# A change to a kernel

A Trainium2 kernel in Tile. Each change is traced through the code before it is run; then its result is given, and at the end why.

## The inputs

From the reference program:

~~~python
D_MODEL = 1024
BATCH = 1
SEQ = 256
DEPTH = 2
GRID_W = 64
CTX_LEN = 256
QBLOCK = 128
ROPE_BASE = 10000.0
EPS = 1e-6
RNN_WIDTH = D_MODEL
RNN_BLOCKS = 8
RNN_BLOCK_W = RNN_WIDTH // RNN_BLOCKS
CONV_W = 4
LRU_C = 8.0
MLA_HEADS = 16
MLA_Q_RANK = 3 * D_MODEL // 8
MLA_KV_RANK = D_MODEL // 4
MLA_NOPE = 64
MLA_ROPE = 32
MLA_V = 64
MLA_SCALE = (MLA_NOPE + MLA_ROPE) ** -0.5
DIFF_HEADS = 8
DIFF_HD = 64
DIFF_V = 2 * DIFF_HD
DIFF_SCALE = DIFF_HD ** -0.5
FFN_HIDDEN = -(-8 * D_MODEL // (3 * 256)) * 256
N_BRANCH = 3
IN_SPLITS = (RNN_WIDTH, RNN_WIDTH, MLA_Q_RANK, MLA_KV_RANK, MLA_ROPE,
             DIFF_HEADS * 2 * DIFF_HD, DIFF_HEADS * 2 * DIFF_HD, DIFF_HEADS * DIFF_V,
             N_BRANCH * D_MODEL)
IN_COLS = sum(IN_SPLITS)
kernel_name = "hybrid_rglru_mla_diffattn_dit_prefix"
~~~

The reference program's inputs, by name, type and shape:

~~~text
x: float32 [1, 256, 1024]
c: float32 [1, 1024]
ctx: float32 [1, 256, 1024]
c_ctx: float32 [1024]
w_mod: float32 [2, 1024, 6144]
b_mod: float32 [2, 6144]
norm1_g: float32 [2, 1024]
norm2_g: float32 [2, 1024]
w_in: float32 [2, 1024, 8864]
conv_w: float32 [2, 4, 1024]
conv_b: float32 [2, 1024]
lru_wa: float32 [2, 2, 8, 128, 128]
lru_ba: float32 [2, 2, 1024]
lru_wi: float32 [2, 2, 8, 128, 128]
lru_bi: float32 [2, 2, 1024]
lru_lambda: float32 [2, 2, 1024]
mla_qn_g: float32 [2, 384]
mla_w_uq: float32 [2, 384, 1536]
mla_kvn_g: float32 [2, 256]
mla_w_ukv: float32 [2, 256, 2048]
mla_q_g: float32 [2, 96]
mla_k_g: float32 [2, 96]
diff_q_g: float32 [2, 64]
diff_k_g: float32 [2, 64]
diff_lambda: float32 [2, 4, 64]
diff_subln_g: float32 [2, 128]
w_br_a: float32 [2, 1024, 1024]
w_br_b: float32 [2, 1024, 1024]
w_br_c: float32 [2, 1024, 1024]
w_out: float32 [2, 1024, 1024]
w_ffn_in: float32 [2, 1024, 5632]
w_ffn_out: float32 [2, 2816, 1024]
~~~

## The kernel

This version passes the check below. Parts that the changes do not touch are left out, as marked.

~~~python
import math
from collections import deque
from contextlib import ExitStack
import concourse.bass as bass
import concourse.tile as tile
from concourse import mybir
from concourse.masks import make_identity
from concourse._compat import with_exitstack
F32 = mybir.dt.float32
F32R = mybir.dt.float32r
I32 = mybir.dt.int32
AF = mybir.ActivationFunctionType
ALU = mybir.AluOpType
AX = mybir.AxisListType
PSUM = bass.MemoryType.PSUM
P = 128
D = 1024
KT = 8
SEQ = 256
CTX = 256
T = SEQ + CTX
LAYERS = 2
HID = 2816
FT = HID // P
GRID_W = 64
EPS = 1e-6
N1, N2, CW, CB, BA, BI, LA, QN, KVN, SUB, GQ, GK, BM = 0, 8, 16, 48, 56, 72, 88, 104, 107, 109, 110, 111, 112
NPRM = 160
RQ, RK, RDQ, RDK = 0, 32, 64, 128
NROW = 192
W_RX, W_RG, W_MG, W_DQ, W_DK, W_DV, W_BA, W_BB, W_BC, W_OUT, W_G, W_U = 0, 4, 8, 20, 24, 28, 32, 36, 40, 44, 48, 59
NPAIR = 70
@with_exitstack
def tile_hybrid(ctx: ExitStack, tc: tile.TileContext, xt, cvec, prm, row, dlam, rope, wmod, wfm, wcq, wckv, wuq, wukv, wlru, wfo, out):
    nc = tc.nc
    V = nc.vector
    A = nc.scalar
    G = nc.gpsimd
    const = ctx.enter_context(tc.tile_pool(name="const", bufs=1))
    lay = ctx.enter_context(tc.tile_pool(name="lay", bufs=1))
    sm = ctx.enter_context(tc.tile_pool(name="sm", bufs=4))
    big = ctx.enter_context(tc.tile_pool(name="big", bufs=5))
    wp = ctx.enter_context(tc.tile_pool(name="wp", bufs=3))
    dram = ctx.enter_context(tc.tile_pool(name="dram", bufs=1, space=bass.MemoryType.DRAM))
    x = big.tile([P, KT, T], F32, tag="big", name="x0")
    for t in range(0, KT, 2):
        nc.sync.dma_start(x[:, t:t + 2, :], xt[:, t:t + 2, :])
    cv = const.tile([P, KT, 2], F32, name="cv")
    nc.sync.dma_start(cv, cvec)
    prmt, modt = [], []
    for l in range(LAYERS):
        pt_ = const.tile([P, NPRM], F32, name=f"prm{l}")
        nc.sync.dma_start(pt_, prm[l])
        prmt.append(pt_)
        modt.append(const.tile([P, 6, 2, KT], F32, name=f"mod{l}"))
    ident = const.tile([P, P], F32, name="ident")
    make_identity(nc, ident)
    ones = const.tile([P, P], F32, name="ones")
    V.memset(ones, 1.0)
    eps1 = const.tile([P, 1], F32, name="eps1")
    V.memset(eps1, EPS)
    def f(ap):
        return ap.bitcast(F32)
    def split(dH, dL, src, scale=None):
        if scale is None:
            A.activation(dH, src, AF.Copy)
            V.tensor_tensor(out=dL, in0=src, in1=f(dH), op=ALU.subtract)
        else:
            A.activation(dH, src, AF.Copy, scale=scale)
            V.scalar_tensor_tensor(out=dL, in0=src, scalar=scale, in1=f(dH), op0=ALU.mult, op1=ALU.subtract)
    ready = deque()
    def wload(src, n=1024):
        if ready:
            key, H, L = ready.popleft()
            assert key == str(src)
            return H, L
        st = wp.tile([P, 1024], F32, tag="st", name="st")
        nc.sync.dma_start(st[:, :n], src)
        H = wp.tile([P, 1024], F32R, tag="wh", name="wh")
        L = wp.tile([P, 1024], F32R, tag="wl", name="wl")
        split(H[:, :n], L[:, :n], st[:, :n])
        pace[1] += pace[0]
        while pace[1] >= 1:
            pace[1] -= 1
            slow_step(1)
        return H, L
    def ahead(srcs):
        ready.extend([(str(src), *wload(src, n)) for src, n in srcs])
    slow = deque()
    pace = [0.0, 0.0]
    def slow_step(n):
        while n > 0 and slow:
            try:
                next(slow[0])
                n -= 1
            except StopIteration:
                slow.popleft()
    def mm3(ps, wH, wL, xH, xL, start, stop, skip=False):
        nc.tensor.matmul(ps, wH, xH, start=start, stop=False, skip_group_check=skip)
        nc.tensor.matmul(ps, wH, xL, start=False, stop=False, skip_group_check=skip)
        nc.tensor.matmul(ps, wL, xH, start=False, stop=stop, skip_group_check=skip)
    def rsqrt(ss, scale, eps, n, name, add=None):
        v = sm.tile([P, n], F32, tag="rqv", name=name + "v", bufs=2)
        t = sm.tile([P, n], F32, tag="rqt", name=name + "t", bufs=2)
        y = sm.tile([P, n], F32, tag="rqy", name=name, bufs=8)
        if add is None:
            V.tensor_scalar(out=v, in0=ss, scalar1=scale, scalar2=eps, op0=ALU.mult, op1=ALU.add)
        else:
            V.scalar_tensor_tensor(out=v, in0=ss, scalar=scale, in1=add, op0=ALU.mult, op1=ALU.add)
        V.tensor_scalar(out=y.bitcast(I32), in0=v.bitcast(I32), scalar1=1, scalar2=None, op0=ALU.logical_shift_right)
        V.tensor_scalar(out=y.bitcast(I32), in0=y.bitcast(I32), scalar1=-1, scalar2=0x5F3759DF, op0=ALU.mult, op1=ALU.add)
        for _ in range(3):
            G.tensor_tensor(out=t, in0=y, in1=y, op=ALU.mult)
            G.tensor_tensor(out=t, in0=t, in1=v, op=ALU.mult)
            G.tensor_scalar(out=t, in0=t, scalar1=-0.5, scalar2=1.5, op0=ALU.mult, op1=ALU.add)
            G.tensor_tensor(out=y, in0=y, in1=t, op=ALU.mult)
        return y
    queue = deque()
    credit = [0.0]
    def fill(ns):
        credit[0] += ns
        while credit[0] > 0 and queue:
            try:
                credit[0] -= next(queue[0])
            except StopIteration:
                queue.popleft()
        if not queue:
            credit[0] = 0.0
    def flush():
        while queue:
            fill(1e6)
    def run(gen):
        for _ in gen:
            pass
    def mm_ns(n):
        return n / 2.4 + 2.5
    cth = const.tile([P, KT, 2], F32, name="cth")
    A.activation(cth, cv, AF.Tanh, scale=0.5)
    V.tensor_scalar(out=cv, in0=cv, scalar1=0.5, scalar2=None, op0=ALU.mult)
    cs = const.tile([P, KT, 32], F32, name="cs")
    V.memset(cs, 0.0)
    V.scalar_tensor_tensor(out=cs[:, :, 0:2], in0=cth, scalar=1.0, in1=cv, op0=ALU.add, op1=ALU.mult)
    def mod_vector(l, s, pst_, mst):
        ps = pst_("ps_mod")
        for k in range(KT):
            st = wp.tile([P, 1024], F32, tag="st", name="st")
            nc.sync.dma_start(st, wmod[l, k * P:(k + 1) * P, s * D:(s + 1) * D])
            for g in range(4):
                nc.tensor.matmul(
                    ps[32 * g:32 * g + 32, 0:256], cs[:, k, :], st[:, g * 256:(g + 1) * 256],
                    start=(k == 0), stop=(k == KT - 1), tile_position=(0, 32 * g),
                )
            yield 440
        ms = mst()
        A.activation(ms[:, :256], ps[:, 0:256], AF.Copy)
        pst = pst_("pst")
        for j in range(2):
            nc.tensor.transpose(pst[:, j * P:(j + 1) * P], ms[:, j * P:(j + 1) * P], ident)
        m = modt[l]
        for v in range(2):
            for j in range(2):
                V.tensor_tensor(
                    out=m[:, s, v, :].rearrange("p (g j) -> p g j", j=2)[:, :, j],
                    in0=pst[:, j * P:(j + 1) * P].rearrange("p (g r) -> p g r", r=32)[:, :, v],
                    in1=prmt[l][:, BM + s * KT:BM + (s + 1) * KT].rearrange("p (g j) -> p g j", j=2)[:, :, j],
                    op=ALU.add,
                )
        yield 220
    def halves(TQ):
        return [(0, 0, SEQ)] + ([(1, SEQ, T)] if TQ == T else [])
    def norm_stats(TQ, ps, t_sq):
        held = {}
        def sq(x, t):
            s = t_sq()[:, :TQ]
            A.activation(s, x[:, t, :TQ], AF.Square)
            held[t] = s
            if t % 2 == 1:
                V.tensor_tensor(out=held[t - 1], in0=held[t - 1], in1=held.pop(t), op=ALU.add)
        def total(p):
            nc.tensor.matmul(ps[:, :TQ], ones, held.pop(2 * p), start=(p == 0), stop=(p == KT // 2 - 1))
        return sq, total
    def norm_rstd(TQ, ps, rstd):
        nc.scalar.preload_act_table_set("natural_log_exp_and_others")
        A.activation(rstd[:, :TQ], ps[:, :TQ], AF.Ln, scale=1.0 / D, bias=eps1)
        A.activation(rstd[:, :TQ], rstd[:, :TQ], AF.Exp, scale=-0.5)
    def norm_scale(x, t, TQ, rstd, u):
        V.tensor_tensor(out=u[:, :TQ], in0=x[:, t, :TQ], in1=rstd[:, :TQ], op=ALU.mult)
    def norm_gain(l, TQ, gcol, ssc):
        am = sm.tile([P, 2, KT], F32, tag="am", name="am", bufs=2)
        for v, c0, c1 in halves(TQ):
            V.scalar_tensor_tensor(out=am[:, v, :], in0=modt[l][:, ssc, v, :], scalar=1.0, in1=prmt[l][:, gcol:gcol + KT], op0=ALU.add, op1=ALU.mult)
        return am
    def norm_out(l, t, TQ, am, ssh, u, hH, hL):
        for v, c0, c1 in halves(TQ):
            V.tensor_scalar(out=u[:, c0:c1], in0=u[:, c0:c1], scalar1=am[:, v, t:t + 1], scalar2=modt[l][:, ssh, v, t:t + 1], op0=ALU.mult, op1=ALU.add)
        split(hH[:, t, :TQ], hL[:, t, :TQ], u[:, :TQ])
    def fm_block(l, widx, i):
        return wfm[l, widx + i // 2, i % 2], 1024
    def gemm_fm(l, widx, npair, xH, xL, TQ, ps_, consume, k_first=False):
        for p in range(npair):
            pss = [ps_(f"ps{j}") for j in range(2)]
            for hf in range(2):
                H, L = wload(*fm_block(l, widx, 2 * p + hf))
                H = H.rearrange("p (k n) -> p k n", n=256)
                L = L.rearrange("p (k n) -> p k n", n=256)
                order = [(j, kk) for kk in range(4) for j in range(2)] if k_first and p == 0 else [(j, kk) for j in range(2) for kk in range(4)]
                for i, (j, kk) in enumerate(order):
                    k = hf * 4 + kk
                    mm3(pss[j][:, :TQ], H[:, kk, j * P:(j + 1) * P], L[:, kk, j * P:(j + 1) * P], xH[:, k, :TQ], xL[:, k, :TQ], k == 0, k == KT - 1)
                    if k == KT - 1:
                        consume(2 * p + j, pss[j])
                    if i % 4 == 3:
                        yield 12 * mm_ns(TQ)
    def gemm_tm(l, widx, xH, xL, toks, ps_, consume):
        pss = [ps_(f"pst{i}").rearrange("p (t n) -> p t n", t=2) for i in range(len(toks) // 2)]
        for hf in range(2):
            H, L = wload(wfm[l, widx, hf])
            H = H.rearrange("p (k n) -> p k n", n=256)
            L = L.rearrange("p (k n) -> p k n", n=256)
            for i, tt in enumerate(toks):
                for kk in range(4):
                    k = hf * 4 + kk
                    mm3(pss[i // 2][:, i % 2, :], xH[:, k, tt * P:(tt + 1) * P], xL[:, k, tt * P:(tt + 1) * P], H[:, kk, :], L[:, kk, :], k == 0 and i % 2 == 0, k == KT - 1 and i % 2 == 1, True)
                if hf == 1 and i % 2 == 1:
                    consume(toks[i - 1], pss[i // 2])
                yield 12 * mm_ns(256)
    lam_inits = [0.8 - 0.6 * math.exp(-0.3 * l) for l in range(LAYERS)]
    def layer_params(l, t_tmp):
        pm = prmt[l]
        lam_init = lam_inits[l]
        rw = lay.tile([P, NROW], F32, tag="rw", name="rw")
        nc.sync.dma_start(rw, row[l])
        def lt(shape, name):
            return lay.tile(shape, F32, tag=name, name=name)
# ... lines 235 to 253 left out
        V.tensor_tensor(out=gkk[0:64], in0=pm[0:64, GQ:GQ + 1], in1=pm[0:64, GK:GK + 1], op=ALU.mult)
        gsub = lt([P, 1], "gsub")
        V.tensor_scalar(out=gsub, in0=pm[:, SUB:SUB + 1], scalar1=1.0 - lam_init, scalar2=None, op0=ALU.mult)
# ... lines 257 to 260 left out
        V.tensor_tensor(out=dl, in0=dl, in1=r4[:, :, 1, :], op=ALU.mult)
        dls = lt([P, 2], "dls")
        V.tensor_reduce(out=dls, in_=dl, axis=AX.X, op=ALU.add)
        A.activation(dls, dls, AF.Exp)
        nlam = lt([P, 1], "nlam")
        V.tensor_tensor(out=nlam, in0=dls[:, 1:2], in1=dls[:, 0:1], op=ALU.subtract)
        V.tensor_scalar(out=nlam, in0=nlam, scalar1=lam_init, scalar2=None, op0=ALU.subtract)
        la = pm[:, LA:LA + 16]
        ax = lt([P, 16], "ax")
        V.tensor_scalar(out=ax, in0=la, scalar1=-1.0, scalar2=None, op0=ALU.mult)
        V.tensor_tensor(out=ax, in0=ax, in1=la, op=ALU.max)
        ey = lt([P, 16], "ey")
        A.activation(ey, ax, AF.Exp, scale=-1.0)
        sv = lt([P, 16], "sv")
        V.tensor_scalar(out=sv, in0=ey, scalar1=2.0, scalar2=None, op0=ALU.add)
        V.reciprocal(out=sv, in_=sv)
        V.tensor_tensor(out=sv, in0=sv, in1=ey, op=ALU.mult)
        s2 = lt([P, 16], "s2")
        V.tensor_tensor(out=s2, in0=sv, in1=sv, op=ALU.mult)
# ... lines 280 to 284 left out
        V.tensor_tensor(out=po, in0=po, in1=sv, op=ALU.mult)
        V.tensor_scalar(out=ax, in0=la, scalar1=-1.0, scalar2=0.0, op0=ALU.mult, op1=ALU.max)
        nsp = lt([P, 2, KT], "nsp")
        V.scalar_tensor_tensor(out=nsp.rearrange("p a b -> p (a b)"), in0=po, scalar=2.0, in1=ax, op0=ALU.mult, op1=ALU.add)
        V.tensor_scalar(out=nsp, in0=nsp, scalar1=-4.0, scalar2=None, op0=ALU.mult)
        hb = lt([P, 2, 2, KT], "hb")
        V.tensor_scalar(out=hb.rearrange("p a b c -> p (a b c)"), in0=pm[:, BA:BA + 32], scalar1=0.5, scalar2=None, op0=ALU.mult)
        return rw, tabs, gkk, gsub, nlam, nsp, hb
    xspill = dram.tile([P, KT, T], F32, name="xspill")
    yspill = dram.tile([P, KT, T], F32, name="yspill")
    for l in range(LAYERS):
        last = l == LAYERS - 1
        TQ = SEQ if last else T
        qtoks = [0, 1] if last else [0, 1, 2, 3]
        nq = len(qtoks)
        alltoks = [0, 1, 2, 3]
        pm, md = prmt[l], modt[l]
        with ExitStack() as c1:
            wk = c1.enter_context(tc.tile_pool(name=f"wk{l}", bufs=2, reuse_waits="tile"))
            pp = c1.enter_context(tc.tile_pool(name=f"pp{l}", bufs=1, space=PSUM, reuse_waits="tile"))
            def tmp(tag, bufs, shape=(P, 512), dt=F32, name=None):
                return wk.tile(list(shape), dt, tag=tag, name=name or tag, bufs=bufs)
            def t_tok(name):
                return tmp("tok", 8, (P, 384), name=name)
            def t_qk(name, dt=F32R):
                return tmp("qk", 6, dt=dt, name=name)
            def t_cq(name, dt=F32R):
                return tmp("cq", 10, dt=dt, name=name)
            def t_v(name, dt=F32R):
                return tmp("v", 6, dt=dt, name=name)
            def t_p(name):
                return tmp("p", 4, name=name)
            def t_pt(name, dt=F32R):
                return tmp("pt", 6, dt=dt, name=name)
            def t_sc():
                return tmp("sc", 2, name="scr")
            def ps_mm(name):
                return pp.tile([P, 512], F32, tag="mm", name=name, bufs=3)
            def ps_po(name):
                return pp.tile([P, 512], F32, tag="po", name=name, bufs=1)
            def ps_tr(name):
                return pp.tile([P, 512], F32, tag="tr", name=name, bufs=2)
            def ps_sc(name):
                return pp.tile([P, 512], F32, tag="sc", name=name, bufs=2)
            lr_first = [(wckv[l, c], 576) for c in range(3)]
            if l == 0:
                rw, tabs, gkk, gsub, nlam, nsp, hb = layer_params(0, t_sc)
                ps_n, rstd = ps_po("ps_norm"), t_v("rstd", F32)
                sq, total = norm_stats(T, ps_n, lambda: t_p("sq"))
# ... lines 334 to 340 left out
                for t in range(KT):
                    norm_scale(x, t, T, rstd, x[:, t, :])
                run(mod_vector(0, 0, ps_mm, t_sc))
                run(mod_vector(0, 1, ps_mm, t_sc))
                ahead(lr_first)
                hH = big.tile([P, KT, T], F32R, tag="big", name="hH")
                hL = big.tile([P, KT, T], F32R, tag="big", name="hL")
# ... lines 348 to 350 left out
            oH = big.tile([P, KT, T], F32R, tag="big", name="oH")
            oL = big.tile([P, KT, T], F32R, tag="big", name="oL")
            acc = big.tile([P, KT, T], F32, tag="big", name="acc")
# ... lines 354 to 366 left out
            def softmax_raw(S, sc_ap, dst, total=None):
                st = sm.tile([P, 4], F32, tag="st4", name="st4", bufs=12)
                V.tensor_reduce(out=st[:, 0:1], in_=S, axis=AX.X, op=ALU.max, negate=True)
                V.tensor_tensor(out=st[:, 1:2], in0=st[:, 0:1], in1=sc_ap, op=ALU.mult)
                A.activation(dst, S, AF.Exp, scale=sc_ap, bias=st[:, 1:2], accum_out=st[:, 2:3] if total is None else total)
                if total is None:
                    V.reciprocal(out=st[:, 3:4], in_=st[:, 2:3])
                return st[:, 3:4]
# ... lines 375 to 395 left out
            def pv(vH, vL, pT):
                o = ps_po("po")
                for i, kt in enumerate((2, 3, 0, 1)):
                    pH, pL, n = pT[kt]
                    ks = slice(kt * P, (kt + 1) * P)
                    nc.tensor.matmul(o[:, :n], vH[:, ks], pH, start=(i == 0), stop=False, skip_group_check=True)
                    nc.tensor.matmul(o[:, :n], vH[:, ks], pL, start=False, stop=False, skip_group_check=True)
                    nc.tensor.matmul(o[:, :n], vL[:, ks], pH, start=False, stop=(i == 3), skip_group_check=True)
                return o
            def scores(qH, qL, kH, kL, tt, K):
                S = ps_sc("S")
                k0 = 0 if tt < 2 else SEQ
                n = T - k0
                mm3(S[:, :n], qH[K, tt * P:(tt + 1) * P], qL[K, tt * P:(tt + 1) * P], kH[K, k0:], kL[K, k0:], True, True)
                return S[:, :n]
            krr = lay.tile([P, 4, 32], F32, tag="krr", name="krr")
            sskr = lay.tile([P, 4], F32, tag="sskr", name="sskr")
            def low_rank(wsrc, n, nf, toks, gcol, pss, extra, res):
                nf_c = nf * P
                for c in range(4):
                    H, L = wload(wsrc[l, c], 2 * n)
                    H = H[:, :2 * n].rearrange("p (k n) -> p k n", n=n)
                    L = L[:, :2 * n].rearrange("p (k n) -> p k n", n=n)
# ... lines 419 to 424 left out
                ss = sm.tile([P, 4], F32, tag="lrss", name="lrss", bufs=2)
                us = {}
                for tt in toks:
                    scr = t_sc()
                    A.activation(scr[:, :nf_c], pss[tt][:, :nf_c], AF.Square, accum_out=ss[:, tt:tt + 1])
                    u = t_tok("lru")
                    A.activation(u[:, :n], pss[tt][:, :n], AF.Copy)
# ... lines 432 to 438 left out
                for i in range(nf):
                    pt = ps_tr("lrt")
                    for tt in toks:
                        nc.tensor.transpose(pt[:, tt * P:(tt + 1) * P], us[tt][:, i * P:(i + 1) * P], ident)
                    rH, rL = t_cq("rH"), t_cq("rL")
                    split(rH[:, :nt * P], rL[:, :nt * P], pt[:, :nt * P], scale=pm[:, gcol + i:gcol + i + 1])
                    res.append((rH, rL))
                    yield 4 * 109
            def kr_part(tt, u):
                kr = u[:, 256:288]
                scr = t_sc()
                A.activation(scr[:, :32], kr, AF.Square, accum_out=sskr[:, tt:tt + 1])
                if tt < 2:
                    rope_tm(krr[:, tt, :].unsqueeze(1), kr.unsqueeze(1), tabs["k"], tt, 1, 32)
                else:
                    V.tensor_tensor(out=krr[:, tt, :], in0=kr, in1=rw[:, RK:RK + 32], op=ALU.mult)
            mq, mk, mv, mqk, mpr, mpt = {}, {}, {}, {}, {}, {}
            def mla_uq(g):
                HA, LA_ = wload(wuq[l, g, :, 0:768], 768)
                HB, LB = wload(wuq[l, g, :, 768:1152], 384)
                wq = [(HA[:, 0:384], LA_[:, 0:384]), (HA[:, 384:768], LA_[:, 384:768]), (HB[:, :384], LB[:, :384])]
                ssq = sm.tile([P, 4, 4], F32, tag="ssq", name="ssq", bufs=2)
                qs = {}
                for tt in qtoks:
# ... lines 463 to 465 left out
                    psv = ps[:, :384].rearrange("p (h d) -> p h d", d=96)
                    scr = t_sc()
                    A.activation(scr[:, :384], ps[:, :384], AF.Square)
                    q_ = t_tok("q_")
                    qv = q_.rearrange("p (h d) -> p h d", d=96)
                    A.activation(qv[:, :, 0:64], psv[:, :, 0:64], AF.Copy)
                    if tt < 2:
                        rope_tm(qv[:, :, 64:96], psv[:, :, 64:96], tabs["q"], tt, 4, 32)
                    else:
                        V.tensor_tensor(out=qv[:, :, 64:96], in0=psv[:, :, 64:96], in1=rw[:, RQ:RQ + 32].unsqueeze(1).to_broadcast([P, 4, 32]), op=ALU.mult)
                    V.tensor_reduce(out=ssq[:, tt, :], in_=scr[:, :384].rearrange("p (h d) -> p h d", d=96), axis=AX.X, op=ALU.add)
# ... lines 477 to 480 left out
            def mla_kv(pr):
                H, L = wload(wukv[l, pr // 2].rearrange("p (i n) -> p i n", i=2)[:, pr % 2, :], 512)
                H = H[:, :512].rearrange("p (k n) -> p k n", k=2)
                L = L[:, :512].rearrange("p (k n) -> p k n", k=2)
                vH, vL = t_v("vH"), t_v("vL")
                ssk = sm.tile([P, 4, 2], F32, tag="ssk", name="ssk", bufs=2)
                ks = {}
                for i in range(2):
# ... lines 489 to 492 left out
                    psv = ps.rearrange("p (t h c) -> p t h c", t=2, h=2)
                    scv = t_sc()[:, :256].rearrange("p (t h c) -> p t h c", t=2, h=2)
                    A.activation(scv, psv[:, :, :, 0:64], AF.Square)
                    kt_ = t_tok("kt")
                    kv_ = kt_.rearrange("p (t h d) -> p t h d", t=2, h=2)
# ... lines 498 to 510 left out
            def mla_prep(h):
# ... lines 512 to 520 left out
                kH, kL = t_qk("kH"), t_qk("kL")
                split(kH[:96, :], kL[:96, :], ptk[:96, :], scale=gkk[:96])
                mqk[h] = (qH, qL, kH, kL)
            def mla_sc(h):
                rq = mq[h // 4][1]
                pl, pc = [], []
                for tt in qtoks:
                    S = scores(*mqk[h], tt, slice(0, 96))
                    p_ = pc[0][1] if tt == 3 else t_p("pr")
                    dst = p_[:, :512] if tt < 2 else p_[:, (tt - 2) * 256:(tt - 1) * 256]
                    r = softmax_raw(S, rq[:, tt, h % 4:h % 4 + 1], dst)
                    V.tensor_scalar(out=dst, in0=dst, scalar1=r, scalar2=None, op0=ALU.mult)
                    if tt < 2:
                        pl.append(dst)
                    else:
                        pc.append((dst, p_))
                mpr[h] = (pl, [a for a, _ in pc])
            def mla_pt(h):
                mpt[h] = probs_T(*mpr.pop(h))
            def mla_pv(h):
                o = pv(*mv[h // 2], mpt.pop(h))
                r0 = 64 * (h % 2)
                split(oH[r0:r0 + 64, h // 2, :TQ], oL[r0:r0 + 64, h // 2, :TQ], o[r0:r0 + 64, :TQ])
            def gate_acc(t, ps):
                A.activation(acc[:, t, :TQ], ps[:, :TQ], AF.Tanh, scale=0.5)
            def proj_acc(t, ps):
                V.scalar_tensor_tensor(out=acc[:, t, :TQ], in0=acc[:, t, :TQ], scalar=1.0, in1=ps[:, :TQ], op0=ALU.add, op1=ALU.mult)
# ... lines 548 to 550 left out
            for _ in range(17):
                next(gk)
            gq = low_rank(wcq, 384, 3, qtoks, QN, [ps_sc("lr"), ps_sc("lr")] + ([] if last else [ps_tr("lr"), ps_tr("lr")]), None, cqT)
            for _ in range(4 * nq + 1):
                next(gq)
# ... lines 556 to 582 left out
            def diff_proj(hp):
                def qk_tm(tt0, ps, ss, store, key, ro):
                    scr = t_sc()
                    A.activation(scr, ps.rearrange("p t c -> p (t c)"), AF.Square)
                    for i in range(2):
                        u = t_tok("d" + key)
                        uv = u[:, :256].rearrange("p (h d) -> p h d", d=64)
                        sv_ = ps[:, i, :].rearrange("p (h d) -> p h d", d=64)
                        if tt0 == 0:
                            rope_tm(uv, sv_, tabs[key], i, 4, 64)
                        else:
                            V.tensor_tensor(out=uv, in0=sv_, in1=rw[:, ro:ro + 64].unsqueeze(1).to_broadcast([P, 4, 64]), op=ALU.mult)
                        store[tt0 + i] = u
                    V.tensor_reduce(out=ss[:, tt0:tt0 + 2, :], in_=scr.rearrange("p (t h d) -> p t h d", t=2, d=64), axis=AX.X, op=ALU.add)
                def v_tm(tt0, ps):
                    for hh in range(2):
                        d = [w_[:, tt0 * P:(tt0 + 2) * P].rearrange("p (t c) -> p t c", t=2) for w_ in vv[hh]]
                        split(d[0], d[1], ps[:, :, hh * P:(hh + 1) * P])
                ssq = sm.tile([P, 4, 4], F32, tag="ssq", name="dssq", bufs=2)
                ssk = sm.tile([P, 4, 4], F32, tag="dssk", name="dssk", bufs=2)
                qd, kd = {}, {}
                yield from gemm_tm(l, W_DQ + hp, hH, hL, qtoks, ps_mm, lambda tt0, ps: qk_tm(tt0, ps, ssq, qd, "dq", RDQ))
                rq = rsqrt(ssq[:, :nq, :].rearrange("p a b -> p (a b)"), 1.0, 64 * EPS, nq * 4, "drq")
                drq[hp] = rq.rearrange("p (a b) -> p a b", b=4)
                yield from gemm_tm(l, W_DK + hp, hH, hL, alltoks, ps_mm, lambda tt0, ps: qk_tm(tt0, ps, ssk, kd, "dk", RDK))
                rk = rsqrt(ssk.rearrange("p a b -> p (a b)"), 1.0 / 64, EPS, 16, "drk").rearrange("p (a b) -> p a b", b=4)
                yield 1
                for tt in range(4):
                    uv = kd[tt][:, :256].rearrange("p (h d) -> p h d", d=64)
                    V.tensor_tensor(out=uv, in0=uv, in1=rk[:, tt, :].unsqueeze(2).to_broadcast([P, 4, 64]), op=ALU.mult)
                dq_[hp], dk_[hp] = qd, kd
                yield 1
                vv = [(t_v("dvH"), t_v("dvL")) for _ in range(2)]
                dvv[hp] = vv
                yield from gemm_tm(l, W_DV + hp, hH, hL, alltoks, ps_mm, v_tm)
            def need(hp, d):
                while hp not in d:
                    credit[0] = 0.0
                    fill(1)
            def diff_prep(h):
                hp, hh = divmod(h, 2)
                need(hp, dk_)
                ptk = ps_tr("dtrk")
                for tt in range(4):
                    nc.tensor.transpose(ptk[:, tt * P:(tt + 1) * P], dk_[hp][tt][:, hh * P:(hh + 1) * P], ident)
                kH, kL = t_qk("dkH"), t_qk("dkL")
                split(kH, kL, ptk)
                ptq = ps_tr("dtrq")
                for tt in qtoks:
                    nc.tensor.transpose(ptq[:, tt * P:(tt + 1) * P], dq_[hp][tt][:, hh * P:(hh + 1) * P], ident)
                qH, qL = t_cq("dqH"), t_cq("dqL")
                split(qH[:, :TQ], qL[:, :TQ], ptq[:, :TQ])
                dqk[h] = (qH, qL, kH, kL)
            def diff_sc(h, ns):
                s0 = sm.tile([P, 4], F32, tag="s0", name="s0", bufs=4)
                ds0[h] = s0
                hp, hh = divmod(h, 2)
                qk = dqk.pop(h)
                rq = drq[hp]
                pl, pc = [], []
                for tt in qtoks:
                    p1 = pc[0][1] if tt == 3 else t_p("dp1")
                    sl = slice(0, 512) if tt < 2 else slice((tt - 2) * 256, (tt - 1) * 256)
                    p2 = t_p("dp2")
                    rr = []
                    for m, dst, total in ((0, p1[:, sl], s0[:, tt:tt + 1]), (1, p2[:, sl], None)):
                        S = scores(*qk, tt, slice(64 * m, 64 * m + 64))
                        rr.append(softmax_raw(S, rq[:, tt, 2 * hh + m:2 * hh + m + 1], dst, total))
                    V.scalar_tensor_tensor(out=rr[1], in0=rr[1], scalar=s0[:, tt:tt + 1], in1=nlam, op0=ALU.mult, op1=ALU.mult)
                    V.scalar_tensor_tensor(out=p1[:, sl], in0=p2[:, sl], scalar=rr[1], in1=p1[:, sl], op0=ALU.mult, op1=ALU.add)
                    if tt < 2:
                        pl.append(p1[:, sl])
                    else:
                        pc.append((p1[:, sl], p1))
                    fill(ns)
                dpr[h] = (pl, [a for a, _ in pc])
            def diff_pv(h):
                o = pv(*dvv[h // 2][h % 2], dpt.pop(h))
                u = t_cq("so", F32)
                A.activation(u[:, :TQ], o[:, :TQ], AF.Copy)
                pt = ps_tr("subt")
                for tt in qtoks:
                    nc.tensor.transpose(pt[:, tt * P:(tt + 1) * P], u[:, tt * P:(tt + 1) * P], ident)
                scr = t_sc()
                A.activation(scr[:, :TQ], pt[:, :TQ], AF.Square)
                ss = sm.tile([P, 4], F32, tag="lrss", name="subss", bufs=2)
                V.tensor_reduce(out=ss[:, :nq], in_=scr[:, :TQ].rearrange("p (t d) -> p t d", d=P), axis=AX.X, op=ALU.add)
                s0 = ds0.pop(h)
                V.scalar_tensor_tensor(out=s0[:, :nq], in0=s0[:, :nq], scalar=EPS, in1=s0[:, :nq], op0=ALU.mult, op1=ALU.mult)
                rs = rsqrt(ss[:, :nq], 1.0 / P, None, nq, "subr", add=s0[:, :nq])
                V.tensor_tensor(out=u[:, :TQ].rearrange("p (t d) -> p t d", d=P), in0=pt[:, :TQ].rearrange("p (t d) -> p t d", d=P), in1=rs.unsqueeze(2).to_broadcast([P, nq, P]), op=ALU.mult)
                dsub[h] = u
            def diff_sub(h):
                u = dsub.pop(h)
                pt = ps_tr("subt2")
                for tt in qtoks:
                    nc.tensor.transpose(pt[:, tt * P:(tt + 1) * P], u[:, tt * P:(tt + 1) * P], ident)
                split(oH[:, h, :TQ], oL[:, h, :TQ], pt[:, :TQ], scale=gsub)
            def gelu2(j, ps, ge):
                e = t_qk("ge", F32)[:, :TQ]
                A.activation(e, ps[:, :TQ], AF.Square)
                V.tensor_scalar(out=e, in0=e, scalar1=0.044715, scalar2=1.0, op0=ALU.mult, op1=ALU.add)
                V.tensor_tensor(out=e, in0=e, in1=ps[:, :TQ], op=ALU.mult)
                A.activation(e, e, AF.Tanh, scale=math.sqrt(2.0 / math.pi))
                V.scalar_tensor_tensor(out=e, in0=e, scalar=1.0, in1=ps[:, :TQ], op0=ALU.add, op1=ALU.mult)
                ge[j] = e
            def rnn_conv(t, ps, st):
                xr = t_p("xr")
                A.activation(xr, ps, AF.Copy)
                xc = t_cq("xc", F32)
                xr3 = xr.rearrange("p (s t) -> p s t", s=2)
                xc3 = xc.rearrange("p (s t) -> p s t", s=2)
                w = [pm[:, CW + 8 * j + t:CW + 8 * j + t + 1] for j in range(4)]
                A.activation(xc, xr, AF.Identity, scale=w[2], bias=pm[:, CB + t:CB + t + 1])
                for j in (0, 1, 3):
                    o_ = j - 2
                    d0, d1 = max(0, -o_), SEQ - max(0, o_)
                    V.scalar_tensor_tensor(out=xc3[:, :, d0:d1], in0=xr3[:, :, d0 + o_:d1 + o_], scalar=w[j], in1=xc3[:, :, d0:d1], op0=ALU.mult, op1=ALU.add)
                xH, xL = t_qk("xH"), t_qk("xL")
                split(xH, xL, xc)
                st.append((t, xc, xH, xL))
            def rnn_rec(pair, H, L):
                four = []
                for t, xc, xH, xL in pair:
                    for r in range(2):
                        th = []
                        for z in range(2):
                            pg = ps_sc("pg")
                            mm3(pg, H[:, z, r, t % 2, :], L[:, z, r, t % 2, :], xH, xL, True, True)
                            tz = t_pt("tz", F32)
                            A.activation(tz, pg, AF.Tanh, scale=0.5, bias=hb[:, z, r, t:t + 1])
                            th.append(tz)
                        a = t_cq("a", F32)
                        tn = t_cq("tn", F32)
                        sp = nsp[:, r, t:t + 1]
                        A.activation(tn, th[0], AF.Tanh, scale=sp, bias=sp)
                        A.activation(a, th[0], AF.Exp, scale=sp, bias=sp)
                        A.activation(th[0], a, AF.Square)
                        V.scalar_tensor_tensor(out=tn, in0=th[0], scalar=1.0, in1=tn, op0=ALU.add, op1=ALU.mult)
                        V.scalar_tensor_tensor(out=xc if r else th[1], in0=th[1], scalar=1.0, in1=xc, op0=ALU.add, op1=ALU.mult)
                        four.append((t, r, a, tn, xc if r else th[1]))
                        yield 6 * mm_ns(T)
                for t, r, a, tn, g in four:
                    A.activation(tn, tn, AF.Sqrt, scale=-0.25)
                lat, cx = slice(0, SEQ), slice(SEQ, T)
                hs = {}
                for t, r, a, tn, g in four:
                    V.tensor_tensor(out=tn, in0=tn, in1=g, op=ALU.mult)
                    hh = t_v("hh", F32)
                    for sl, h0 in ((cx, 0.0), (lat, hh[:, T - 1:T] if r == 0 else hh[:, SEQ:SEQ + 1])):
                        o_, a_, b_ = hh[:, sl], a[:, sl], tn[:, sl]
                        if r == 1:
                            o_, a_, b_ = o_[:, ::-1], a_[:, ::-1], b_[:, ::-1]
                        V.tensor_tensor_scan(out=o_, data0=a_, data1=b_, initial=h0, op0=ALU.mult, op1=ALU.add)
                    if r == 0:
                        hs = hh
                    else:
                        V.tensor_tensor(out=hs[:, :TQ], in0=hs[:, :TQ], in1=hh[:, :TQ], op=ALU.add)
                        st_y[t] = hs
            st_y = {}
            def rnn_rx(p, st):
                yield from gemm_fm(l, W_RX + p, 1, hH, hL, T, ps_mm, lambda j, ps: rnn_conv(2 * p + j, ps, st))
            def rnn_rg(p):
                H, L = wload(wlru[l, p])
                H = H.rearrange("p (z r n d) -> p z r n d", z=2, r=2, n=2)
                L = L.rearrange("p (z r n d) -> p z r n d", z=2, r=2, n=2)
                ge = {}
                yield from rnn_rec(rst[p], H, L)
                yield from gemm_fm(l, W_RG + p, 1, hH, hL, TQ, ps_mm, lambda j, ps: gelu2(j, ps, ge))
                for j in range(2):
                    t = 2 * p + j
                    V.tensor_tensor(out=ge[j], in0=ge[j], in1=st_y[t][:, :TQ], op=ALU.mult)
                    nc.sync.dma_start(yspill[:, t, :TQ], ge[j])
            rst = [[] for _ in range(4)]
            gts = {}
            def branch_gate(mgi, p):
                def gate(j, ps):
                    gt = t_v("gt", F32)[:, :TQ]
                    gts[mgi, 2 * p + j] = gt
                    A.activation(gt, ps[:, :TQ], AF.Tanh, scale=0.5)
                yield from gemm_fm(l, W_MG + mgi * 4 + p, 1, hH, hL, TQ, ps_mm, gate)
            def branch_proj(widx, mgi, p, after=None):
                def proj(j, ps):
                    t = 2 * p + j
                    gt = gts.pop((mgi, t))
                    V.scalar_tensor_tensor(out=gt, in0=gt, scalar=1.0, in1=ps[:, :TQ], op0=ALU.add, op1=ALU.mult)
                    V.tensor_tensor(out=acc[:, t, :TQ], in0=acc[:, t, :TQ], in1=gt, op=ALU.add)
                    if after is not None:
                        after(t)
                yield from gemm_fm(l, widx + p, 1, oH, oL, TQ, ps_mm, proj)
            queue.append(diff_proj(0))
            need(0, dk_)
            run(gemm_fm(l, W_BB, 2, oH, oL, TQ, ps_mm, proj_acc))
            diff_prep(0)
            queue.append(gemm_fm(l, W_BB + 2, 2, oH, oL, TQ, ps_mm, lambda t, ps: proj_acc(4 + t, ps)))
            for i in range(10):
                if i % 2 == 0 and i < 6:
                    queue.append(diff_proj(i // 2 + 1))
                if i == 7:
                    queue.append(rnn_rx(0, rst[0]))
                    queue.append(branch_gate(2, 0))
                if i < 7:
                    diff_prep(i + 1)
                if i > 1:
                    diff_sub(i - 2)
                if 0 < i < 9:
                    dpt[i - 1] = probs_T(*dpr.pop(i - 1))
                if i < 8:
                    diff_sc(i, 3000)
                if 0 < i < 9:
                    diff_pv(i - 1)
                fill(3000)
            flush()
            for s in range(2, 6) if l == 0 else range(3, 6):
                slow.append(mod_vector(l, s, ps_tr, t_sc))
            pace[0] = 0.6
            for p in range(4):
                queue.append(branch_proj(W_BC, 2, p))
                queue.append(branch_gate(2, p + 1) if p < 3 else branch_gate(0, 0))
                if p < 3:
                    for ns in rnn_rx(p + 1, rst[p + 1]):
                        fill(ns * 0.7)
                for ns in rnn_rg(p):
                    fill(ns * 0.7)
            flush()
            for t in range(KT):
                y = t_cq("y", F32)
                nc.sync.dma_start(y[:, :TQ], yspill[:, t, :TQ])
                split(oH[:, t, :TQ], oL[:, t, :TQ], y[:, :TQ], scale=0.5)
            mm_ = {}
            def merged(t):
                if t % 2 == 1 and t > 1:
                    if not mm_:
                        mm_["H"] = big.tile([P, KT, T], F32R, tag="big", name="mH")
                        mm_["L"] = big.tile([P, KT, T], F32R, tag="big", name="mL")
                    for t_ in (t - 3, t - 2) + ((t - 1, t) if t == KT - 1 else ()):
                        split(mm_["H"][:, t_, :TQ], mm_["L"][:, t_, :TQ], acc[:, t_, :TQ], scale=0.5)
            run(branch_gate(0, 1))
            for p in range(4):
                run(branch_proj(W_BA, 0, p, merged))
                if p < 2:
                    run(branch_gate(0, p + 2))
            ahead([fm_block(l, W_OUT, i) for i in range(2)])
            mH, mL = mm_["H"], mm_["L"]
            x = big.tile([P, KT, T], F32, tag="big", name="x1")
            for t in range(KT):
                nc.sync.dma_start(x[:, t, :TQ], xspill[:, t, :TQ])
            def resid(s):
                def go(t, ps):
                    for v, c0, c1_ in halves(TQ):
                        V.scalar_tensor_tensor(out=x[:, t, c0:c1_], in0=ps[:, c0:c1_], scalar=md[:, s, v, t:t + 1], in1=x[:, t, c0:c1_], op0=ALU.mult, op1=ALU.add)
                return go
            ps_n, rstd = ps_po("ps_norm"), t_cq("rstd", F32)
            sq, total = norm_stats(TQ, ps_n, lambda: t_p("sq"))
            def out_tile(t, ps):
                resid(2)(t, ps)
                sq(x, t)
# ... lines 840 to 848 left out
            h2H = big.tile([P, KT, T], F32R, tag="big", name="h2H")
            h2L = big.tile([P, KT, T], F32R, tag="big", name="h2L")
# ... lines 851 to 854 left out
        with ExitStack() as c1:
            wk = c1.enter_context(tc.tile_pool(name=f"fk{l}", bufs=4, reuse_waits="tile"))
            pp = c1.enter_context(tc.tile_pool(name=f"fp{l}", bufs=6, space=PSUM, reuse_waits="tile"))
            def ps_mm(name):
                return pp.tile([P, 512], F32, tag="mm", name=name)
            def ps_md(name):
                return pp.tile([P, 512], F32, tag="md", name=name, bufs=2)
            def t_f(tag, bufs):
                return wk.tile([P, 512], F32, tag=tag, name=tag, bufs=bufs)
# ... lines 864 to 868 left out
            a0 = big.tile([P, KT, T], F32R, tag="big", name="a0")
            a1 = big.tile([P, KT, T], F32R, tag="big", name="a1")
            for j in range(FT):
                if j < KT:
                    aH[j], aL[j] = a0[:, j, :], a1[:, j, :]
                else:
                    aH[j] = wk.tile([P, T], F32R, tag="aH", name="aH", bufs=FT - KT)
                    aL[j] = wk.tile([P, T], F32R, tag="aL", name="aL", bufs=FT - KT)
            for p in range(FT // 2):
                gp = {}
                def act(j, ps):
                    th = t_f("th", 4)[:, :TQ]
                    A.activation(th, ps[:, :TQ], AF.Tanh, scale=0.5)
                    V.scalar_tensor_tensor(out=th, in0=th, scalar=1.0, in1=ps[:, :TQ], op0=ALU.add, op1=ALU.mult)
                    gp[j] = th
                def up(j, ps):
                    t = 2 * p + j
                    V.tensor_tensor(out=gp[j], in0=gp[j], in1=ps[:, :TQ], op=ALU.mult)
                    split(aH[t][:, :TQ], aL[t][:, :TQ], gp[j], scale=0.5)
                run(gemm_fm(l, W_G + p, 1, h2H, h2L, TQ, ps_mm, act, p == 0))
                run(gemm_fm(l, W_U + p, 1, h2H, h2L, TQ, ps_mm, up))
# ... lines 890 to 894 left out
            for q in range(2):
                pss = [ps_mm(f"po{j}") for j in range(4)]
                for c in range(FT // 2):
                    H, L = wload(wfo[l, q, c])
                    H = H.rearrange("p (k n) -> p k n", n=512)
                    L = L.rearrange("p (k n) -> p k n", n=512)
# ... lines 901 to 906 left out
                for j in range(4):
                    resid(5)(4 * q + j, pss[j])
                    if last:
                        t = 4 * q + j
                        nc.sync.dma_start(out[:, t, :], x[:, t, :SEQ])
                    else:
                        sq(x, 4 * q + j)
            if not last:
# ... lines 915 to 921 left out
                hH = big.tile([P, KT, T], F32R, tag="big", name="hH")
                hL = big.tile([P, KT, T], F32R, tag="big", name="hL")
                for t in range(KT):
                    u = t_f("th", 4)
                    norm_scale(x, t, T, rstd, u)
                    norm_out(l + 1, t, T, am, 0, u, hH, hL)
                for t in range(KT):
                    nc.sync.dma_start(xspill[:, t, :], x[:, t, :])
def _pack(inputs):
# ... lines 931 to 933 left out
    def cols(a, n):
        return np.ascontiguousarray(a.reshape(n, P).T)
    def pairs(w):
        K, N = w.shape
        return w.reshape(2, 4, P, N // 256, 256).transpose(3, 0, 2, 1, 4).reshape(N // 256, 2, P, 1024)
# ... lines 939 to 943 left out
        def pad(v):
            return np.concatenate([v, np.zeros(P - v.shape[0], f32)])[:, None]
# ... lines 946 to 955 left out
        wfm.append(np.concatenate([pairs(s) for s in (
            seg[0], seg[1], seg[8], seg[5], seg[6], seg[7], g["w_br_a"][l], g["w_br_b"][l], g["w_br_c"][l], g["w_out"][l],
            g["w_ffn_in"][l][:, :HID], g["w_ffn_in"][l][:, HID:])], 0))
# ... lines 959 to 969 left out
    def tables(rot):
        n = rot // 4
        freqs = np.power(f32(10000.0), -np.arange(n, dtype=f32) / f32(n)).astype(f32)
        t = np.arange(SEQ)
        ang = np.concatenate([(t // GRID_W).astype(f32)[:, None] * freqs, (t % GRID_W).astype(f32)[:, None] * freqs], 1).astype(f32)
        c, s = np.cos(ang).astype(f32), np.sin(ang).astype(f32)
        return np.repeat(c, 2, 1), np.stack([-s, s], 2).reshape(SEQ, rot)
# ... lines 977 to 979 left out
_INS = ["xt", "cvec", "prm", "row", "dlam", "rope", "wmod", "wfm", "wcq", "wckv", "wuq", "wukv", "wlru", "wfo"]
def kernel(**inputs):
# ... lines 982 to 986 left out
    args = [nc.dram_tensor(n, arrays[n].shape, mybir.dt.from_np(arrays[n].dtype), kind="ExternalInput").ap() for n in _INS]
    args.append(nc.dram_tensor("out", (P, KT, SEQ), F32, kind="ExternalOutput").ap())
# ... lines 989 to 994 left out
~~~

## The check

Each version is built for the chip and then run in the instruction-level simulator with its race detector on. The run must end, and the outputs must be finite and agree with the reference within bounds. A version can fail by a data race, a semaphore race, a deadlock, NaN or inf, wrong values, a read of memory that it has not written, or a refusal by the build. The simulator fills memory that was never written with NaN and refuses most reads of bytes that still belong to an earlier tile. Tile gives a tile its slot at its first write; tiles of one tag take their slots in the order in which the code first writes them, while other ready work may be reordered; a deadlock over slots is found when the kernel is built. The race detector takes semaphore waits and drains, with what follows from them, as order. Queue order serves between TensorE's matmuls and transposes, except in the row-tile case below; on another engine it does not order a compute instruction's write after an earlier compute instruction's read, whatever the distance. It also counts as data races, when nothing orders them, two engines on one PSUM bank and 32-partition quadrant, reads included; two matmuls from different row tiles of one tiling mode into one bank and quadrant; and two Pool instructions in which different Q7 cores both read or both write the same 16 partitions, the cores being counted from each operand's start partition. A wait on an engine's compute instruction covers its earlier compute instructions. Most reads of SBUF or PSUM bytes last written under another tensor's name are refused, padding included.

## Change 1, to the kernel above

~~~diff
--- before.py
+++ after.py
@@ -115,6 +115,8 @@
             G.tensor_scalar(out=t, in0=t, scalar1=-0.5, scalar2=1.5, op0=ALU.mult, op1=ALU.add)
             G.tensor_tensor(out=y, in0=y, in1=t, op=ALU.mult)
         return y
+    def issue_after(b, a):
+        tc.add_manual_dep(b.ins, a.ins.name, mybir.DependencyInfo(mybir.DependencyClass.NoSync, mybir.DependencyReason.DATA), reason="one table for all")
     queue = deque()
     credit = [0.0]
     def fill(ns):
@@ -718,12 +720,12 @@
                         A.activation(tn, th[0], AF.Tanh, scale=sp, bias=sp)
                         A.activation(a, th[0], AF.Exp, scale=sp, bias=sp)
                         A.activation(th[0], a, AF.Square)
-                        V.scalar_tensor_tensor(out=tn, in0=th[0], scalar=1.0, in1=tn, op0=ALU.add, op1=ALU.mult)
+                        root = V.scalar_tensor_tensor(out=tn, in0=th[0], scalar=1.0, in1=tn, op0=ALU.add, op1=ALU.mult)
                         V.scalar_tensor_tensor(out=xc if r else th[1], in0=th[1], scalar=1.0, in1=xc, op0=ALU.add, op1=ALU.mult)
                         four.append((t, r, a, tn, xc if r else th[1]))
                         yield 6 * mm_ns(T)
                 for t, r, a, tn, g in four:
-                    A.activation(tn, tn, AF.Sqrt, scale=-0.25)
+                    issue_after(A.activation(tn, tn, AF.Sqrt, scale=-0.25), root)
                 lat, cx = slice(0, SEQ), slice(SEQ, T)
                 hs = {}
                 for t, r, a, tn, g in four:
~~~

### Trace

1. The diff, hunk by hunk.
- Hunk 1 adds `issue_after(b, a)`, which calls `tc.add_manual_dep(b.ins, a.ins.name, ...)` with class `NoSync` and reason `DATA`. It allocates no tile and emits no instruction.
- Hunk 2, first line, binds `root` to the VectorE `scalar_tensor_tensor(out=tn, in0=th[0], scalar=1.0, in1=tn, ...)` in `rnn_rec`. The operands are the same as before.
- Hunk 2, second line, gives each ScalarE `A.activation(tn, tn, AF.Sqrt, scale=-0.25)` an edge involving `root`. The tags near it are "cq" (10 slots: `xc`, `a`, `tn`), "pt" (6: `tz`), "sc" PSUM (2: `pg`) and "v" (6: `hh`, `gt`).

2. Which instruction is `root`? `pair` is `rst[p]`, with two entries, t = 2p and 2p+1, and `r` runs 0, 1. For p = 0 the trips are (0,0), (0,1), (1,0), (1,1); call them 0 to 3. The Sqrt loop starts after the last `yield`, so `root` is the write of tn3. For p = 1 it is (3,1), for p = 3 it is (7,1). `root` is local to each generator and is bound in all four calls of both layers.

3. Direction of the edge. The call passes the Sqrt's instruction object and `root`'s name, with the stated reason "one table for all". The helper's name puts b after a. A dependency recorded on an instruction under another's name fits that reading: the Sqrt depends on `root`. Under the opposite reading, Sqrt3 reads the tn3 that `root` writes and the edge would close a cycle. The printed shape of the call, object first and name second, supports Sqrt after `root`, which is program order.

4. Can the edge close a cycle over data? `root` needs `A.activation(th[0], a, AF.Square)` and the Tanh into tn3, which need `pg` and `xH`, `xL`. All come before the Sqrt loop in the text, and none reads a Sqrt result. The edge points from earlier code to later code.

5. Can it close a cycle over slots? Holding Sqrt0 to Sqrt2 keeps a0..a2, tn0..tn2 and g alive until tn3 exists. Previously trip 0 could drain early, so the count matters.
- "cq": xc0, xc1 of `rst[p]`, plus two `xc` of `rst[p + 1]`, since `rnn_rx(p + 1, ...)` is written first for p < 3. That makes 4.
- Trip 0 adds tn0, a0 (6); trip 1 adds two (8). xc0 is kept as g1 by `out=xc if r else th[1]`. Trip 2 adds two (10). Trip 3 needs 12.

6. Twelve against `tmp("cq", 10, ...)` must be resolved. In the passing code, trip 3 can get slots by early drain: Sqrt0, then `tn*g`, then the two scans release a0 and tn0. Those scans need an `hh` slot in "v" and nothing from trip 3. The scheduler may issue this ready work while tn3 waits for a slot, so 10 slots suffice there. For p = 3 no look-ahead `xc` exists and the count is 2 + 8 = 10, which fits.

7. With the new edge, p = 0, layer 0. The ten live tiles are xc(0), xc(1), xc(2), xc(3), a0, tn0, a1, tn1, a2, tn2. Who can release one before tn3 is written?
- xc(0) is g1, last read by `V.tensor_tensor(out=tn, in0=tn, in1=g, ...)`, which follows Sqrt1.
- xc(1) becomes g3, read after Sqrt3.
- xc(2), xc(3) are read in `rnn_rec(rst[1])`, whose `tn`, `a` tiles are first written after tn3. The gate multiply on xc(2) with `out=xc` leaves it as g until its own Sqrt.
- a0..a2 and tn0..tn2 are read by the scans, after their Sqrts.
xc(2) and xc(3) are first written before tn0, as tiles of one tag follow code order, so they cannot be postponed. tn3 waits for a slot, every release waits for a Sqrt, every Sqrt waits for `root`, and `root` waits for tn3. The cycle is closed.

8. Remaining places. "pt" holds th1 of trips 0 and 2 plus two `tz` of trip 3, 4 of 6. "v" and the PSUM `pg` slots are not in the cycle. No semaphore wait is removed: Sqrt k still follows the write of tn k through the tile's data dependency. Values and operands are unchanged.

9. Weighing. The slot cycle of step 7 arises on every schedule for p = 0, 1, 2, since 12 tiles must be live in 10 slots. The opposite edge direction of step 3 would also give a cycle. The build is expected to stop on a deadlock before any simulation.

Verdict before the run: it deadlocks (chance of passing: 7 in 100).

### Result

The version deadlocked.

~~~text
DeadlockException: Deadlock detected!
Tile hb_10400 (needed by I-10401, InstTensorScalarPtr from kernel.py::293) is waiting for a slot of tag 'hb' (without tag= or offset=, a tile's tag is its name) of pool 'lay' (bufs=1); all of that tag's slots are held by hb_178.
Tile nsp_10397 (needed by I-10398, InstTensorScalarPtr from kernel.py::290) is waiting for a slot of tag 'nsp' (without tag= or offset=, a tile's tag is its name) of pool 'lay' (bufs=1); all of that tag's slots are held by nsp_175.
Tile tn_7491 (needed by I-7492, InstActivation from kernel.py::720) is waiting for a slot of tag 'cq' of pool 'wk0' (bufs=10); all of that tag's slots are held by a_7419, a_7452, a_7471, tn_7420, tn_7453, tn_7472, xc_6984, xc_7028, xc_7343, xc_7392.
Tile wh_7957 (needed by I-7959, InstActivation from kernel.py::66) is waiting for a slot of tag 'wh' (without tag= or offset=, a tile's tag is its name) of pool 'wp' (bufs=3); all of that tag's slots are held by wh_7717, wh_7811, wh_7836.
Tile ps1_7714 (needed by I-7774, InstMatmult from kernel.py::99) is waiting for a slot of tag 'mm' of pool 'pp0' (bufs=3); all of that tag's slots are held by ps0_7497, ps0_7713, ps1_7498.
Tile st_8021 (needed by I-8022, InstDMACopy from kernel.py::149) is waiting for a slot of tag 'st' (without tag= or offset=, a tile's tag is its name) of pool 'wp' (bufs=3); all of that tag's slots are held by st_7955, st_7987, st_8014.
Tile tz_7870 (needed by I-7871, InstActivation from kernel.py::715) is waiting for a slot of tag 'pt' of pool 'wk0' (bufs=6); all of that tag's slots are held by tz_7417, tz_7469, tz_7482, tz_7819, tz_7825, tz_7864.
Tile pg_7885 (needed by I-7886, InstMatmult from kernel.py::99) is waiting for a slot of tag 'sc' of pool 'pp0' (bufs=2); all of that tag's slots are held by pg_7866, pg_7879.
If the tiles on a line above must be live at the same time, raise bufs= for their tag or give some of them another tag.
  line 991, in kernel: with tile.TileContext(nc) as tc:
~~~

## Trying a fix

Step 7 found it: `tn_7491` is its tn3, and the ten holders are its four `xc`, three `a` and three `tn`. The fault needs two fewer "cq" tiles; moving `tn` to "p", used here only by short-lived `xr`, takes no added space.

~~~diff
--- before.py
+++ after.py
@@ -716,5 +716,5 @@
                             th.append(tz)
                         a = t_cq("a", F32)
-                        tn = t_cq("tn", F32)
+                        tn = t_p("tn")
                         sp = nsp[:, r, t:t + 1]
                         A.activation(tn, th[0], AF.Tanh, scale=sp, bias=sp)
~~~

"cq" then holds four `xc` and four `a`, 8 of 10. "p" holds four `tn`, exactly 4 of 4: earlier `xr` tiles are freed by their convolutions, and later ones wait for scans already written in the code. Shape and dtype stay the same. The remaining risk is a fault hidden so far: the last Sqrt has both the `NoSync` edge and a data dependency on `root`. A pass is likely. Chance of passing: 84 in 100.

The patched version passed the check.

The run confirms that the slot deadlock is gone and that no data race shows with the last Sqrt carrying both the `NoSync` edge and its data dependency; the patched version was not run on a chip. The patch cures the fault and keeps every edge to `root`. It adds a wait: the `xr` tiles of the next look-ahead wait for "p" slots until scans release `tn`.

## Why change 1 failed

Tiles of one tag that must be live together cannot exceed its `bufs`, and an ordering edge that delays a tile's last use lengthens its life just as a data dependency can. The rule comes from the code and the message. The same allocations stood in the original kernel, where the first Sqrt and scans could run early and free slots for the last trip. With the edge, no schedule exists.

On a chip. The build stops while the instructions are being ordered, so no program exists and nothing reaches a chip.

The trace in hindsight. Step 7 decided it, built on the count in step 5: its ten live tiles match the holders in the message, and the waiting tile is the fourth `tn`. Both steps hold.

Step 3 inferred the direction of `add_manual_dep` from the shape of the call. The patched version keeps that call, which the reverse direction would turn into a cycle, so the Sqrt follows `root`. The message shows one instance in 'wk0', likely p = 0; what step 9 claims for p = 1, 2 was not seen separately. No deciding step rested on left-out lines.

To carry over. When a manual ordering edge holds a loop's consumers behind the last trip's producer, count every tile of each tag that then stays live, look-ahead tiles included, against `bufs`. A kernel that passed may have fitted only because early trips drained first.
